# A change to a kernel

A Trainium2 kernel in raw Bass. Each change is traced through the code before it is run; then its result is given, and at the end why.

## The inputs

From the reference program:

~~~python
D_MODEL = 1024
BATCH = 1
SEQ = 256
DEPTH = 1
MIX_WIDTH = 512
N_BRANCH = 4
MLA_HEADS = 8
QK_NOPE = 64
QK_ROPE = 32
V_HEAD = 64
Q_LORA = 384
KV_LORA = 256
ROPE_THETA = 10000.0
Q_BLOCK = 128
POOL_WINDOWS = (2, 4, 8, 16)
POOL_GROUP = MIX_WIDTH // 4
SSD_HEADS = 8
SSD_HEADDIM = 64
SSD_GROUPS = 2
SSD_STATE = 64
SSD_CHUNK = 128
CONV_WIDTH = 4
SSD_XBC = SSD_HEADS * SSD_HEADDIM + 2 * SSD_GROUPS * SSD_STATE
LRU_BLOCKS = 8
LRU_BLOCK = MIX_WIDTH // LRU_BLOCKS
LRU_C = 8.0
D_FF = 4 * D_MODEL
PLE_DIM = 256
EPS = 1e-6
SPLIT_SIZES = (Q_LORA, KV_LORA, QK_ROPE,
               MIX_WIDTH,
               MIX_WIDTH, SSD_XBC, SSD_HEADS,
               MIX_WIDTH, MIX_WIDTH,
               N_BRANCH * D_MODEL)
IN_COLS = sum(SPLIT_SIZES)
DEPTH_2 = 2
HEAD_DIM = 64
N_HEADS = D_MODEL // HEAD_DIM
ATTN_WIDTH = N_HEADS * HEAD_DIM
ATTN_SCALE = HEAD_DIM ** -0.5
N_MIXERS = 4
ROW_CHUNK = 128
REL_BUCKETS = 32
REL_MAX_DIST = 2048
SB_CLIP = 60.0
NSA_KV_HEADS = 4
def setup_inputs(seed=0):
    out = dict(first_inputs(seed))
    for name, value in second_inputs(seed + 1).items():
        if name != "x":
            out[name + "_2"] = value
    return out
def setup_inputs(seed=0):
    import zlib
    import numpy as np
    out = dict(_drawn_inputs(seed))
    spreads = {}
    factors = {'q_norm': 8.0,
     'kv_norm': 2.879,
     'lru_b_a': 60.42,
     'lru_b_i': 30.833,
     'g_ple': 4.548,
     'rel_table_2': 6.982,
     'ln2_g_2': 8.77,
     'ln2_b_2': 11.67,
     'ssd_conv_b': 4.332}
    for name, (base, spread) in spreads.items():
        noise = np.random.default_rng([zlib.crc32(name.encode()), seed]).standard_normal(out[name].shape)
        drawn = base * np.exp(spread * noise) if base else spread * noise
        out[name] = jnp.asarray(drawn.astype(out[name].dtype))
    for name, factor in factors.items():
        out[name] = (out[name] * factor).astype(out[name].dtype)
    return out
~~~

## The kernel

This version passes the check below. Parts that the changes do not touch are left out, as marked.

~~~python
from contextlib import ExitStack
import numpy as np
import concourse.bass as bass
from concourse import mybir
F32 = mybir.dt.float32
BF16 = mybir.dt.bfloat16
F16 = mybir.dt.float16
I32 = mybir.dt.int32
U32 = mybir.dt.uint32
ALU = mybir.AluOpType
ACT = mybir.ActivationFunctionType
AX = mybir.AxisListType
P = 128
S = 256
T = S // P
D = 1024
KD = D // P
MIX = 512
KM = MIX // P
# ... lines 20 to 28 left out
NE = 16
# ... lines 30 to 36 left out
TURN_BANKS = {1: (0, 4), 2: (0, 4), 3: (4, 6), 4: (4, 6), 5: (6, 6), 6: (6, 6), 7: (6, 6)}
W_POW, A_POW = 2.0 ** 8, 2.0 ** 3
SUM_POW = W_POW * A_POW
MIX_POW = A_POW * 0.5 / SUM_POW
H_POW = 4.0
RING = 6
HALF = 2048
HIS = 4
FF0, DIL0, DOUT0, MOE0, SBI0, SBO0, MOE1 = 24, 43, 61, 63, 87, 93, 95
SLOTS = MOE1 + 24
def in_experts(n):
    return MOE0 <= n < SBI0 or MOE1 <= n < SLOTS
ORDER = ((0,), (1,), (2,), (8, 9), (10, 11), (4,), (12, 13), (5,), (14, 15), (6,), (7,), (3,))
# ... lines 50 to 70 stand in the diff
FILL_DVE = [(4 if n < 3 else 6) + sum(dve_fills(x) for x in FILL_ORDER[:n]) for n in FILL_AT]
# ... lines 72 to 77 stand in the diff
    r = UNITS[i][0][0]
    return r // 2 if raw(r) else r - 4
def few_before(i):
    return sum(j < i for j in FEW)
def first_unit(i):
    return UNITS[i][1] != 1
def singles_before(i):
    return sum(not is_pair(j) for j in range(i))
def up_halves(i):
    return [("up", r, b) for b in range(2) for r in UNITS[i][0]]
def down_halves(i):
    return [("down", r) for r in UNITS[i][0]]
FIRST_SINGLE = next(i for i in FEW if not is_pair(i))
EXPERT_HALVES = up_halves(0) + down_halves(0)
# ... lines 92 to 94 left out
EXPERT_AT = {x: i for i, x in enumerate(EXPERT_HALVES)}
RELEASES = up_halves(1) + down_halves(1)
for _i in range(2, NU + 2):
    _up = up_halves(_i) if _i < NU and UNITS[_i][1] != 0 else []
    _down = down_halves(_i - 2) if _i >= 4 and UNITS[_i - 2][1] != 0 else []
    RELEASES += _up[:1] + _down + _up[1:] if _i == NU - 1 else _up + _down
def half_shapes(n):
    if in_experts(n):
        n0 = MOE0 if n < SBI0 else MOE1
# ... lines 104 to 112 left out
def expert_key(h):
    n0 = MOE0 if h < 2 * SBI0 else MOE1
    return EXPERT_HALVES[h - 2 * n0] if in_experts(h // 2) else None
NH = 2 * SLOTS
HSHAPE = [s for n in range(SLOTS) for s in half_shapes(n)]
LAND_BY = [32 if h // 2 == 1 or (expert_key(h) and expert_key(h)[0] == "up") else 16 for h in range(NH)]
RELEASED = [h + 1 if not expert_key(h) else 2 * (MOE0 if h < 2 * SBI0 else MOE1) + RELEASES.index(expert_key(h)) + 1
            for h in range(NH)]
SLOT, SLOT_FREE, LANDED, HI_BUF, HI_FREE, SPLIT_NO = [], [], [], [], [], []
_slot, _landed, _hi = [0] * (RING + 3), [0] * (RING + 3), [0] * 8
for _h in range(NH):
    _key = expert_key(_h)
    _late = bool(_key) and _key[1] > 0
    if _key == EXPERT_HALVES[0]:
        _slot[RING + 2] = _h + RELEASES.index(up_halves(7)[-1]) + 1
    if _h < 2 * MOE0:
        _s, _b = _h % RING, _h % HIS
    else:
        _s = min(range(RING + (0 if not _late else 2 if _key == RELEASES[-1] else 3)), key=lambda s: (_slot[s], s))
        _b = min(range(8 if _late else 6), key=lambda b: (_hi[b], b))
    SLOT.append(_s)
    SLOT_FREE.append(_slot[_s])
# ... lines 135 to 144 stand in the diff
              ("ssd_conv_b", 6), ("ssd_norm", 4), ("lru_conv_w", 16), ("lru_conv_b", 4),
              ("lru_b_a", 4), ("lru_b_i", 4), ("lru_lambda", 4), ("g_mlp", 8), ("g_ple", 8), ("g_final", 8))
LN_ROWS = (("ln1_g_2", 0), ("ln1_b_2", 0), ("ln2_g_2", 0), ("ln2_b_2", 0), ("ln1_g_2", 1), ("ln1_b_2", 1))
PROW = {}
_at = 0
for _name, _n in PARAM_ROWS:
# ... lines 151 to 154 left out
def constants():
# ... lines 156 to 183 left out
    earlier = (np.arange(4)[:, None] > np.arange(4)[None, :]).astype(f).reshape(-1)
    e = np.arange(1, NE)
    rows = np.concatenate([inv, earlier, NE - 1 - e, 16 * S + e]).reshape(1, 62).repeat(P, 0).astype(f)
    return {"c_mats": mats, "c_band": band.astype(f), "c_onehot": onehot,
            "c_relmask": relmask.reshape(P, 3 * S), "c_rows": rows}
def build(nc, a, out):
    ctx = ExitStack()
    with ctx:
        sems = {}
        def sig(name):
            if name not in sems:
                sems[name] = ctx.enter_context(nc.semaphore(name))
            return sems[name]
# ... lines 197 to 211 left out
        ARENA = 24640
        arena = sb("arena", [P, ARENA])
        ps = ctx.enter_context(nc.psum_tensor("ps", [P, 8, 512], F32))
# ... lines 215 to 226 left out
        gates = take(T * 4 * D).rearrange("p (t n) -> p t n", t=T)
# ... lines 228 to 232 left out
        up = u_up.rearrange("p (t n) -> p t n", t=T)
# ... lines 234 to 245 left out
        half = lambda v: v.bitcast(F16)
# ... lines 247 to 356 left out
        y_hi, y_lo = (half(u_y[:, o:o + D // 2]) for o in (0, D // 2))
        x_rows = u_y.rearrange("p (b s) -> p b s", b=2)
        hT_hi, hT_lo = (half(take(DE)).rearrange("p (b n) -> p b n", b=2) for _ in range(2))
        hT_f = take(2 * DE).rearrange("p (b n) -> p b n", b=2)
        slot_of = half(take(T * D // 2)).rearrange("p (t s) -> p t s", t=T)
        tok16 = half(take(4 * S)).rearrange("p (c s) -> p c s", c=8)
        score, r_v, r_rank, r_cmp, r_gate = (take(T * NE) for _ in range(5))
        m16 = half(take(T * NE // 2))
        r_gs, r_gr, r_best = (take(8) for _ in range(3))
        r_den = take(4)
        r_cnt = take(3 * NE)
        r_key = take(2 * (NE - 1)).rearrange("p (a e) -> p a e", a=2)
        r_sorted = take(NE).rearrange("p (a k) -> p a k", a=2)
        r_perm = take((NE - 1) ** 2).rearrange("p (k e) -> p k e", e=NE - 1)
        r_pos = take(T * (NE - 1)).rearrange("p (t e) -> p t e", t=T)
        r_slot = take(T * 12).rearrange("p (t k) -> p t k", t=T)
        r_rank_gate = take(T * (NE - 1)).rearrange("p (t k) -> p t k", t=T)
        g_hi, g_lo = (half(take(T * 12 // 2)).rearrange("p (t k) -> p t k", t=T) for _ in range(2))
# ... lines 375 to 381 stand in the diff
        block = ctx.enter_context(nc.Block())
        EVAC, _n = [], {"A": 0, "D": 0}
        for e in "ADAADDAD" + "A" * 8:
            _n[e] += 1
            EVAC.append((sig("out_by_act" if e == "A" else "out_by_dve"), _n[e]))
        def dil_turned(m, i):
            eng, n = (("act", 1), ("dve", 1), ("act", 2), ("dve", 2), ("dve", 3), ("act", 3))[i]
# ... lines 389 to 399 left out
        def _(sp):
# ... lines 401 to 403 left out
            def halves(n, w, c0):
# ... lines 405 to 421 left out
            sp.dma_start(brow[:, :], bcast(a["p_brow"], 24 + NE)).then_inc(sig("ld_rows"), 16)
# ... lines 423 to 484 left out
            def gb(m):
                layer, name = m // 2, ("ln1", "ln2")[m % 2]
                sp.wait_ge(sig("x_full"), m + 1)
                if m == 0:
                    sp.wait_ge(sig("dil_pv"), KD)
                sp.dma_start(ln_gb[:, 0, :], bcast(a[name + "_g_2"], D, layer * D)).then_inc(sig("ld_gb"), 16)
                sp.dma_start(ln_gb[:, 1, :], bcast(a[name + "_b_2"], D, layer * D)).then_inc(sig("ld_gb"), 16)
            def experts(layer, n0, gains=None):
# ... lines 493 to 516 left out
                sp.wait_ge(sig("route_dve"), DVE_STEPS * layer + ROUTE_DVE["ids"])
# ... lines 518 to 603 left out
        def _(pe):
            def weights(h, later=0):
                pe.wait_ge(sig("w_lo"), SPLIT_NO[h] + later)
                return operands(h)
            def rounded(h, later=0):
                pe.wait_ge(sig("w_hi"), SPLIT_NO[h] + later)
                return operands(h)
            def rest_of(h, later=0):
                pe.wait_ge(sig("w_lo"), SPLIT_NO[h] + later)
            def transposes(i, src, chunks, sem_name, first_bank=4):
# ... lines 614 to 639 left out
            def gemm_tok(n, bank, cols, turn=None, mid=None):
                for b in range(2):
# ... lines 642 to 644 left out
                    for t in range(T):
                        hi, lo = slice(t * P, (t + 1) * P), slice(S + t * P, S + (t + 1) * P)
                        for k in range(4):
                            kk = 4 * b + k
# ... lines 649 to 652 left out
                    for t in range(T):
                        for k in range(4):
                            kk = 4 * b + k
# ... lines 656 to 660 left out
            def gemm_tiles(n, banks, ready, aT=act16, later=0, mid=None):
                for t in range(T):
                    hi, lo = slice(t * P, (t + 1) * P), slice(S + t * P, S + (t + 1) * P)
                    for s in range(2):
                        for b in range(2):
# ... lines 666 to 669 left out
                            for k in range(4):
                                kk = 4 * b + k
# ... lines 672 to 676 left out
                            for k in range(4):
                                kk = 4 * b + k
# ... lines 679 to 686 left out
            def gemm_T(n, bank, chunks, between=None):
                for b in range(2):
                    w_h, w_l = rounded(2 * n + b)
                    for v in (w_h, w_l):
                        if v is w_l:
                            rest_of(2 * n + b)
                        for c in range(chunks):
                            o, cols = (c % 2) * S, slice(c * P, (c + 1) * P)
                            for k in range(4):
                                kk = 4 * b + k
                                for u in (0, S) if v is w_h else (0,):
                                    ins = pe.matmul(ps[:, bank + c // 2, o:o + S], v[:, k, cols], act16[:, kk, u:u + S],
                                                    start=(v is w_h and kk + u + c % 2 == 0), stop=(v is w_l and kk == KD - 1),
                                                    skip_group_check=True)
# ... lines 701 to 723 left out
            for k in range(5):
                src, kk = (cq, k) if k < 3 else (ckv, k - 3)
# ... lines 726 to 746 left out
            for b, k0, kn in ((0, 0, 2), (1, 2, 1)):
                w_h, w_l = weights(10 + b)
                for t in range(T):
                    hi, lo = slice(t * P, (t + 1) * P), slice(S + t * P, S + (t + 1) * P)
                    for h in range(2):
                        c = slice(h * 384, (h + 1) * 384)
                        for k in range(kn):
                            for i, (u, v) in enumerate(((hi, w_h), (hi, w_l), (lo, w_h))):
                                ins = pe.matmul(ps[:, 4 + 2 * t + h, 0:384], cT[:, k0 + k, u], v[:, k, c],
                                                start=(k0 + k + i == 0), stop=(k0 + k == 2 and i == 2),
                                                skip_group_check=True)
# ... lines 758 to 890 left out
            def branch(i, yT, b, t):
                w_h, w_l = weights(2 * (18 + i) + b)
                hi, lo = slice(t * P, (t + 1) * P), slice(S + t * P, S + (t + 1) * P)
                for k in range(2):
                    kk = 2 * b + k
# ... lines 896 to 925 left out
            def split_T(n, aT, bank, ready, later=0):
                for b in range(2):
                    ready(b)
                    w_h, w_l = rounded(2 * n + b, later)
                    for c in range(4):
                        for k in range(4):
                            kk = 4 * b + k
# ... lines 933 to 935 left out
                    for c in range(4):
                        for k in range(4):
                            kk = 4 * b + k
# ... lines 939 to 941 left out
            def split_tile(t, ready):
                rows = act16.rearrange("p k (v t s) -> p k v t s", v=2, t=T)[:, :, :, t, :]
                for b in range(2):
                    ready(b)
                    w_h, w_l = operands(2 * FF0 + b) if t else weights(2 * FF0 + b)
                    for c in range(4):
                        to = ps[:, c, :].rearrange("p (v t s) -> p v t s", v=2, t=T)[:, :, t, :]
                        for k in range(4):
                            kk = 4 * b + k
                            cols = slice(c * P, (c + 1) * P)
                            pe.matmul(to, w_h[:, k, cols], rows[:, kk, :, :], start=(t == kk == 0), stop=False,
                                      skip_group_check=True)
# ... lines 954 to 970 left out
            def ff2(i, b, t, made=False):
                w_h, w_l = (operands if made else rounded)(2 * (FF0 + 8 + i) + b)
                for m, (u, v) in enumerate(((hid_hi, w_h), (hid_lo, w_h), (hid_hi, w_l))):
                    if m == 2 and not made:
                        rest_of(2 * (FF0 + 8 + i) + b)
                    for k in range(2):
                        kk = KM * i + 2 * b + k
# ... lines 978 to 1094 left out
            def last_values(s, bank, b):
                w_h, w_l = weights(2 * (DIL0 + 4 + s) + b, 24)
                for t in range(T):
                    hi, lo = slice(t * P, (t + 1) * P), slice(S + t * P, S + (t + 1) * P)
                    for k in range(4):
                        kk = 4 * b + k
# ... lines 1101 to 1121 left out
            def dil_o_ready(t, b):
                pe.wait_ge(sig("dil_lo"), KD // 2 * (b + 1))
            gemm_tiles(DOUT0, (0, 2), dil_o_ready, mid={(1, 0, 1): lambda: turn_tile(5, 0)})
            def experts(layer, n0, turn):
                def router(t):
                    for k in range(KD):
                        ins = pe.matmul(ps[:, 1, t * NE:(t + 1) * NE], rowsT[:, k, t * P:(t + 1) * P], router_w[:, k, :],
                                        start=(k == 0), stop=(k == KD - 1))
# ... lines 1130 to 1133 left out
                def gate_and_up(v, k):
                    return v.rearrange("p k n -> p (k n)").rearrange("p (a k n) -> p k a n", a=2, k=4)[:, k, :, :]
                def hidden_ready(i):
                    if is_pair(i):
                        pe.wait_ge(sig("moe_hT_hi"), NU * layer + i + 1)
                    else:
                        pe.wait_ge(sig("moe_hT"), singles_before(NU) * layer + singles_before(i) + 1)
                def up(i, part=(0, 1)):
                    ranks, t = UNITS[i]
                    bank = 4 + i % 2
                    if i >= 2:
                        hidden_ready(i - 2)
# ... lines 1146 to 1152 stand in the diff
                                kk = 4 * b + k
                                for j in range(2):
                                    ins = pe.matmul(ps[64 * j:64 * j + 64, bank, :], xg_f[:, kk, c + 64 * j:c + 64 * j + 64],
                                                    gate_and_up(w[j], k), start=(kk == 0), stop=(kk == KD - 1),
                                                    skip_group_check=True)
                                    if k == 3:
                                        ins.then_inc(sig("w_used"), 1)
                        return
                    if t is None:
                        if i == FIRST_SINGLE:
                            filled(15)
                        u, c = (xg_hi, xg_lo), slice(P * block_of(i), P * block_of(i) + P)
                    else:
                        u, c = (aT_hi, aT_lo), slice(P * t, P * t + P)
                    for b in part:
                        h = 2 * n0 + EXPERT_AT["up", ranks[0], b]
                        w_h, w_l = operands(h) if t == 1 else rounded(h)
                        for m, (x, w) in enumerate(((u[0], w_h), (u[1], w_h), (u[0], w_l))):
                            if m == 2 and t != 1:
                                rest_of(h)
                            for k in range(4):
                                kk = 4 * b + k
# ... lines 1175 to 1185 left out
                def down(i):
                    ranks, t = UNITS[i]
# ... lines 1188 to 1192 left out
                    if is_pair(i):
# ... lines 1194 to 1196 left out
                        for f in range(2):
                            for h in range(2):
                                for j in range(2):
                                    ins = pe.matmul(ps[64 * j:64 * j + 64, 6 + h, :],
                                                    hT_f[:, i % 2, f * P + 64 * j:f * P + 64 * j + 64],
                                                    w[j][:, f, h * 512:(h + 1) * 512], start=(f == 0), stop=(f == 1),
                                                    skip_group_check=True)
# ... lines 1204 to 1210 left out
                    bank, first = (6, True) if t is None else (2 * t, i < 2)
                    for m, (x, w) in enumerate(((hT_hi, w_h), (hT_lo, w_h), (hT_hi, w_l))):
                        if m == 2 and t != 1:
                            rest_of(2 * n0 + EXPERT_AT["down", ranks[0]])
                        for f in range(2):
                            c = slice(f * P, (f + 1) * P)
                            for h in range(2):
                                ins = pe.matmul(ps[:, bank + h, :], x[:, i % 2, c], w[:, f, h * 512:(h + 1) * 512],
                                                start=(first and f + m == 0), stop=(t is None and f == 1 and m == 2),
                                                skip_group_check=True)
# ... lines 1221 to 1231 left out
                        ins.then_inc(sig("w_used" if h else "first_tile"), 1)
                def token_tile(i, t, done=False):
                    for h in range(2):
                        for y in (y_hi, y_lo):
                            ins = pe.matmul(ps[:, 2 * t + h, :], tok16[:, block_of(i), t * P:(t + 1) * P],
                                            y[:, h * 512:(h + 1) * 512], start=False, stop=(done and y is y_lo),
                                            skip_group_check=True)
# ... lines 1239 to 1247 left out
                def counts():
                    pe.wait_ge(sig("x_full"), 1)
                    pe.wait_ge(sig("route_dve"), DVE_STEPS * layer + ROUTE_DVE["best"])
# ... lines 1251 to 1256 left out
                def filled(f):
                    pe.wait_ge(sig("route_act"), ACT_STEPS * layer + FILL_ACT[f])
                    pe.wait_ge(sig("route_dve"), DVE_STEPS * layer + FILL_DVE[f])
                def gather(f):
                    if f >= 2:
                        filled(f - 2 if f != 8 else 16)
                    pe.wait_ge(sig("route_dve"), DVE_STEPS * layer + ROUTE_DVE["pairs" if f < 8 else "slots"])
                    pe.wait_ge(sig("route_dve"), DVE_STEPS * layer + ROUTE_DVE["rows"])
# ... lines 1265 to 1270 left out
                def gather_gates():
                    filled(6)
                    pe.wait_ge(sig("route_dve"), DVE_STEPS * layer + ROUTE_DVE["gates"])
# ... lines 1274 to 1314 left out
                pe.wait_ge(sig("route_act"), ACT_STEPS * layer + ROUTE_ACT["scores"])
# ... lines 1316 to 1357 left out
            def sb_r(m):
                pe.wait_ge(sig("sb_sp"), m + 1)
                bank = 0 if m == H2 // 2 - 1 else 4
                if m and bank:
                    pe.wait_ge(sig("sb_d"), m)
                for j in range(2):
                    pe.matmul(ps[:, bank + j, 0:384], low, sb_l[m][:, j, :], start=True, stop=False,
                              skip_group_check=True)
                    ins = pe.matmul(ps[:, bank + j, P:S], ones, sb_l[m][:, j, S:384], start=False, stop=True,
                                    skip_group_check=True)
# ... lines 1368 to 1392 left out
            def sb_o_ready(t, b):
                pe.wait_ge(sig("sb_lo"), KD // 2 * (b + 1))
            gemm_tiles(SBO0, (0, 2), sb_o_ready, mid={(1, 0, 1): lambda: turn_tile(7, 0)})
            experts(1, MOE1, 7)
        def turned_tile(eng, copy, i, t, half, done, norm):
            eng.wait_ge(sig("xp_pe"), KD * i + 4 * t + 2 * half + 2)
# ... lines 1399 to 1404 left out
        def gains_of(layer):
            def gain(f):
                c = NPROW + 32 * layer + f % 8
                return pcol[:, c:c + 1], pcol[:, c + 8:c + 9]
            return gain
        @block.scalar
        def _(act):
            def copy(dst, src, scale=1.0, bias=None):
                if bias is not None:
                    return act.activation(dst, src, ACT.Identity, scale=scale, bias=bias)
                return act.activation(dst, src, ACT.Copy, scale=scale)
            def hi(h, used=0, turns=0):
# ... lines 1417 to 1420 left out
                copy(hi16(h)[:, 0:kn * c], slot(h)[:, 0:kn * c], W_POW).then_inc(sig("w_hi"), 1)
            def rounded(dst, first_bank, chunks, gains, done):
                for k in range(chunks):
                    ins = copy(dst[:, k, 0:S], ps[:, first_bank + k // 2, (k % 2) * S:(k % 2) * S + S],
                               pcols(gains, k) if gains else A_POW)
                ins.then_inc(sig(done), 1)
# ... lines 1427 to 1433 left out
            def tile_high(i, t, gains):
                for b in range(2):
                    src = ps[:, TURN_BANKS[i][t] + b, :].rearrange("p (k s) -> p k s", k=4)
                    dst = act16[:, 4 * b:4 * b + 4, t * P:(t + 1) * P]
                    act.wait_ge(sig("xp_pe"), KD * i + 4 * t + 2 * b + 2)
# ... lines 1439 to 1457 left out
            act.activation(rope_cs[:, 0, :, :], rope_tmp[:, 0, 0:32].rearrange("p (t f) -> p t f", t=T), ACT.Sin,
                           scale=0.5).then_inc(sig("sines"), 1)
            hi(4)
            act.wait_ge(sig("w_used"), 2)
            copy(cq, bank_pair(0, 384), 1.0 / SUM_POW).then_inc(sig("out_by_act"), 1)
# ... lines 1463 to 1465 left out
            copy(up, bank_pair(2, 512), 1.0 / SUM_POW).then_inc(sig("out_by_act"), 1)
            act.wait_ge(sig("cT_pe"), 1)
            for k in range(5):
                gain = pcols("q_norm", k) if k < 3 else pcols("kv_norm", k - 3)
# ... lines 1470 to 1474 left out
            act.activation(z_silu, bank_pair(3, 512), ACT.Silu, scale=1.0 / SUM_POW).then_inc(sig("out_by_act"), 1)
# ... lines 1476 to 1488 left out
            for t in range(T):
                src = ps[:, 4 + 2 * t:6 + 2 * t, :].rearrange("p b (h d) -> p (b h) d", h=4)
# ... lines 1491 to 1496 left out
            act.activation(lru_g, ps[:, 0:2, :].rearrange("p b (c s) -> p (b c) s", c=2), ACT.Gelu_apprx_tanh,
                           scale=1.0 / SUM_POW).then_inc(sig("out_by_act"), 1)
            act.wait_ge(sig("heads_pe"), 1)
            copy(qT[0:QKD, :, :], ps[0:QKD, 4:8, :].rearrange("p b (h s) -> p (b h) s", h=2)).then_inc(sig("heads"), 1)
# ... lines 1501 to 1510 left out
            copy(kT[0:QKD, :, :], ps[0:QKD, 4:8, :].rearrange("p b (h s) -> p (b h) s", h=2)).then_inc(sig("heads"), 1)
# ... lines 1512 to 1523 left out
            def xs_out():
                act.wait_ge(sig("xs_pe"), 1)
                copy(xs_tok, ps[:, 6:8, :]).then_inc(sig("xs_tok"), 1)
            def dm_exp(half):
                act.wait_ge(sig("dm"), half + 1)
# ... lines 1529 to 1577 left out
            act.activation(ydT[:, :, 0:S], lru_g, ACT.Copy, scale=A_POW).then_inc(sig("ydT_hi"), 1)
# ... lines 1579 to 1619 left out
            copy(bias_h, rel_spread[:, :, ::-1]).then_inc(sig("bias_h"), 1)
            tile_high(3, 1, "g_ple")
            def ple_gate(dst, src):
                act.activation(dst, src, ACT.Sigmoid, scale=1.0 / SUM_POW).then_inc(sig("ple_gate"), 1)
# ... lines 1624 to 1637 left out
            def qk_out(n0, s, g, keys, part):
                act.wait_ge(sig("w_used"), 2 * (n0 + s + 1) + g * 12)
# ... lines 1640 to 1660 left out
            def dil_back(m, i):
# ... lines 1662 to 1664 left out
                copy(e, ps[:, 5 + i % 2, 0:384]).then_inc(sig("dil_eT_act"), 1)
            def dil_spread(m):
# ... lines 1667 to 1669 left out
                copy(dil_o, ps[:, 7, S:2 * S]).then_inc(sig("dil_rc"), 1)
            def dil_high(m):
                act.wait_ge(sig("dil_o"), m + 1)
                copy(act16[:, m, 0:S], dil_o, A_POW).then_inc(sig("dil_hi"), 1)
# ... lines 1674 to 1678 left out
            dil_exp(0, 0, 1)
            dil_back(0, 0)
            for i in range(1, KD + 2):
                staged(i, (dil_spread, 2), (lambda m: dil_exp(m, 1, 0), 0), (lambda m: dil_back(m, 2), 1),
                       (lambda m: dil_exp(m, 1, 1), 0), (lambda m: dil_exp(m, 0, 0), 0), (lambda m: dil_exp(m, 0, 1), 0),
                       (dil_high, 2), (lambda m: dil_back(m, 5), 1), (lambda m: dil_back(m, 0), 0))
# ... lines 1685 to 1691 stand in the diff
                    for _ in range(n):
                        hi(halves[nth[0]])
                        nth[0] += 1
                def tile_rounded(t):
                    turned_tile(act, copy, turn, t, 0, "xp_act", 2 * layer)
                    act.wait_ge(sig("xp_dve"), 4 * turn + 2 * t + 2)
                    act.drain()
                    copy(aT_hi[:, :, t * P:(t + 1) * P], rowsT[:, :, t * P:(t + 1) * P], A_POW).then_inc(sig("aT_hi"), 1)
                hi(halves[0])
                hi(halves[1])
                tile_rounded(0)
                hi(halves[2])
                tile_rounded(1)
                act.wait_ge(sig("route_pe"), PE_STEPS * layer + ROUTE_PE["logits"])
                act.activation(score, ps[:, 1, 0:T * NE], ACT.Exp, scale=-1.0).then_inc(sig("route_act"), 1)
                def silu(i):
                    if UNITS[i][1] == 0:
                        act.wait_ge(sig("moe_up"), 4 * layer + sum(UNITS[j][1] == 0 for j in range(i + 1)))
# ... lines 1710 to 1716 stand in the diff
                def y_high(i):
                    act.wait_ge(sig("w_used"), RELEASED[2 * n0 + EXPERT_AT[down_halves(i)[-1]]])
                    copy(y_hi, ps[:, 6:8, :].rearrange("p b n -> p (b n)"), 1.0 if is_pair(i) else A_POW / SUM_POW)\
                        .then_inc(sig("moe_y_hi"), 1)
                def fills(which):
                    for f in which:
                        if not act_fills(f):
                            continue
# ... lines 1725 to 1731 stand in the diff
                            ins = copy(xg_hi[:, f - 8, :], x_rows[:, f % 2, :], A_POW)
                        else:
                            c = 4 if f == FILL_PAIRS else 0
                            ins = copy(tok16[:, c:c + 2, :].rearrange("p c s -> p (c s)"), src, SUM_POW / A_POW)
                        ins.then_inc(sig("route_act"), 1)
                silu(0)
                copy(x_hi, x_norm[:, :, :]).then_inc(sig("route_act"), 1)
# ... lines 1739 to 1744 left out
                for i in range(2, NU - 1):
                    splits(SPLIT_EARLY.get(i, 0))
# ... lines 1747 to 1751 left out
                    splits(SPLIT_LATE.get(i, 0))
# ... lines 1753 to 1765 left out
            for t in range(T):
# ... lines 1767 to 1769 left out
                copy(sbq16[:, :, t * P:(t + 1) * P], actT[:, :, t * P:(t + 1) * P], A_POW).then_inc(sig("aT_hi"), 1)
# ... lines 1771 to 1783 left out
            def sb_high(m):
                act.wait_ge(sig("sb_pv"), m + 1)
                copy(act16[:, m, 0:S], ps[:, 6 + m % 2, 0:S], A_POW).then_inc(sig("sb_hi"), 1)
# ... lines 1787 to 1803 left out
        def _(dve):
            def scaled(dst, src, scale, bias=None):
                if bias is not None:
                    return dve.tensor_scalar(dst, src, scale, bias, ALU.mult, ALU.add)
                return dve.tensor_scalar(dst, src, scale, None, ALU.mult)
            def lo(h, more=0):
                kn, c = HSHAPE[h]
                dve.wait_ge(sig("w_hi"), SPLIT_NO[h] + more)
# ... lines 1812 to 1817 left out
            def remainders(dst, first_bank, chunks, gains, rounded, done):
                dve.wait_ge(sig(rounded), 1)
# ... lines 1820 to 1828 left out
            def tile_low(i, t, gains):
                for b in range(2):
                    src = ps[:, TURN_BANKS[i][t] + b, :].rearrange("p (k s) -> p k s", k=4)
                    rows = act16[:, 4 * b:4 * b + 4, :]
# ... lines 1833 to 1884 left out
            for t in range(T):
                dve.wait_ge(sig("rstd_ready"), t + 1)
                scaled(x_norm[:, t, :], x_norm[:, t, :], rstd[:, t:t + 1]).then_inc(sig(f"xn{t}_ready"), 1)
# ... lines 1888 to 1951 left out
            def conv_in(dst, first_bank, done=None):
                dve.wait_ge(sig("w_used"), done)
                scaled(dst[:, 0:2, :], ps[:, first_bank, :].rearrange("p (c s) -> p c s", c=2), 1.0 / SUM_POW)
                scaled(dst[:, 2, :], ps[:, first_bank + 1, 0:S], 1.0 / SUM_POW).then_inc(sig("out_by_dve"), 1)
# ... lines 1956 to 2053 left out
            def decay(half):
                dve.wait_ge(sig("cum_pe"), half + 1)
                dve.drain()
                for j in range(4):
                    h = 4 * half + j
                    src = ps[:, 6 + j // 2, (j % 2) * S:(j % 2) * S + S]
# ... lines 2060 to 2062 left out
            def decay_cb(half):
                dve.wait_ge(sig("dm_exp"), half + 1)
# ... lines 2065 to 2156 left out
            for i, b in enumerate((1, 2, 0, 3)):
# ... lines 2158 to 2180 left out
                if i == 0:
                    dve.drain()
                    dve.wait_ge(sig("ydT_hi"), 1)
                    dve.scalar_tensor_tensor(out=ydT[:, :, S:2 * S], in0=lru_g, scalar=A_POW, in1=ydT[:, :, 0:S],
                                             op0=ALU.mult, op1=ALU.subtract).then_inc(sig("ydT"), 1)
# ... lines 2186 to 2297 left out
            def values_out(n0, g):
                for t in range(T):
                    if t == 0:
                        dve.wait_ge(sig("first_tile"), (4 if n0 == DIL0 else 10) + g)
                    else:
                        dve.wait_ge(sig("w_used"), 2 * (n0 + 2) + g * 12)
# ... lines 2304 to 2358 left out
            def dil_low(m):
                dve.wait_ge(sig("dil_hi"), m + 1)
                dve.scalar_tensor_tensor(out=act16[:, m, S:2 * S], in0=dil_o, scalar=A_POW, in1=act16[:, m, 0:S],
                                         op0=ALU.mult, op1=ALU.subtract).then_inc(sig("dil_lo"), 1)
# ... lines 2363 to 2401 left out
            def norm_sums(t):
# ... lines 2403 to 2405 left out
                dve.tensor_scalar(ms[:, t:t + 1], bn_mv[:, t, 1:2], LN_EPS * SUM_POW * SUM_POW, None, ALU.add)\
# ... lines 2407 to 2412 left out
            def ranks_of_four(v, n, rank):
                rows = [P, n, 4, 4]
                above, equal = r_above[:, 0:n, :, :], r_equal[:, 0:n, :, :]
                dve.tensor_tensor(above, v.unsqueeze(2).broadcast_to(rows), v.unsqueeze(3).broadcast_to(rows), ALU.is_gt)
                dve.tensor_tensor(equal, v.unsqueeze(2).broadcast_to(rows), v.unsqueeze(3).broadcast_to(rows), ALU.is_ge)
                dve.drain()
                dve.tensor_tensor(equal, equal, earlier4.unsqueeze(1).broadcast_to(rows), ALU.mult)
                dve.drain()
                dve.tensor_tensor(above, above, equal, ALU.max)
                dve.drain()
                dve.tensor_reduce(rank, above, AX.X, ALU.add)
# ... lines 2424 to 2430 stand in the diff
                    for _ in range(n):
                        lo(halves[nth[0]])
                        nth[0] += 1
                def tile_turned(t):
                    turned_tile(dve, scaled, turn, t, 1, "xp_dve", m)
                def tile_rest(t):
                    c = slice(t * P, (t + 1) * P)
                    dve.wait_ge(sig("aT_hi"), 4 * layer + t + 1)
                    dve.scalar_tensor_tensor(out=aT_lo[:, :, c], in0=rowsT[:, :, c], scalar=A_POW, in1=aT_hi[:, :, c],
                                             op0=ALU.mult, op1=ALU.subtract).then_inc(sig("aT_lo"), 1)
                lo(halves[0])
                lo(halves[1])
# ... lines 2443 to 2465 left out
                dve.wait_ge(sig("route_act"), ACT_STEPS * layer + ROUTE_ACT["scores"])
# ... lines 2467 to 2487 left out
                def gates():
# ... lines 2489 to 2509 left out
                def rank_matrix():
                    n = NE - 1
                    dve.tensor_copy(r_cnt[:, NE:3 * NE - 1], ps[:, 7, NE:3 * NE - 1])
                    for i, k in enumerate((slice(0, 7), slice(7, n))):
                        rows = [P, 7 + i, n]
# ... lines 2515 to 2546 left out
                def weigh(i):
                    ranks, t = UNITS[i]
                    dve.wait_ge(sig("moe_silu"), NU * layer + i + 1)
                    if t is None:
                        g = r_few[:, block_of(i):block_of(i) + 1]
                    elif ranks[0] == 0:
                        g = r_gate[:, NE * t:NE * t + 1]
                    else:
                        g = r_rank_gate[:, t, ranks[0] - 1:ranks[0]]
                    dve.scalar_tensor_tensor(out=h_tok[:, i % 2, :], in0=ps[:, 4 + i % 2, DE:2 * DE], scalar=g,
                                             in1=e_silu[:, i % 2, :], op0=ALU.mult, op1=ALU.mult).then_inc(sig("moe_h"), 1)
                def h_low(i):
                    if is_pair(i):
                        return
                    dve.wait_ge(sig("moe_hT_hi"), NU * layer + i + 1)
                    dve.tensor_tensor(hT_lo[:, i % 2, :], ps[:, 4 + i % 2, 0:DE], hT_hi[:, i % 2, :], ALU.subtract)\
                        .then_inc(sig("moe_hT"), 1)
                def y_low(i):
                    dve.wait_ge(sig("moe_y_hi"), len(FEW) * layer + few_before(i) + 1)
                    dve.scalar_tensor_tensor(out=y_lo, in0=ps[:, 6:8, :].rearrange("p b n -> p (b n)"),
                                             scalar=1.0 if is_pair(i) else A_POW / SUM_POW, in1=y_hi, op0=ALU.mult,
                                             op1=ALU.subtract).then_inc(sig("moe_y_lo"), 1)
                def fills(which):
                    for f in which:
                        if not dve_fills(f):
                            continue
# ... lines 2573 to 2587 stand in the diff
                        ins.then_inc(sig("route_dve"), 1)
                expert_ids()
                gates()
                weigh(0)
                weigh(1)
                rank_matrix()
                h_low(0)
# ... lines 2595 to 2597 left out
                dve.wait_ge(sig("route_act"), ACT_STEPS * layer + ROUTE_ACT["rows"])
                dve.tensor_tensor(x_lo, x_norm[:, :, :], x_hi, ALU.subtract).then_inc(sig("route_dve"), 1)
# ... lines 2600 to 2605 left out
                for i in range(2, NU - 1):
                    splits(SPLIT_EARLY.get(i, 0))
# ... lines 2608 to 2677 left out
            def sb_rest(m):
                dve.wait_ge(sig("sb_r"), m + 1)
                bank = 0 if m == H2 // 2 - 1 else 4
                dve.tensor_tensor(sb_z[m], sb_z[m], ps[:, bank:bank + 2, 0:384], ALU.subtract).then_inc(sig("sb_d"), 1)
            def sb_low(m):
                dve.wait_ge(sig("sb_hi"), m + 1)
                dve.scalar_tensor_tensor(out=act16[:, m, S:2 * S], in0=ps[:, 6 + m % 2, 0:S], scalar=A_POW,
                                         in1=act16[:, m, 0:S], op0=ALU.mult, op1=ALU.subtract).then_inc(sig("sb_lo"), 1)
# ... lines 2686 to 2707 left out
def kernel(**inputs):
# ... lines 2709 to 2713 left out
    rows = [np.asarray(inputs[n]).reshape(-1, P) for n, _ in PARAM_ROWS]
# ... lines 2715 to 2728 left out
~~~

## The check

Each version is built for the chip and then run in the instruction-level simulator with its race detector on. The run must end, and the outputs must be finite and agree with the reference within bounds. A version can fail by a data race, a semaphore race, a deadlock, NaN or inf, wrong values, a read of memory that it has not written, or a refusal by the build. The simulator fills memory that was never written with NaN and refuses most reads of bytes that still belong to an earlier tile.

## Change 1, to the kernel above

~~~diff
--- before.py
+++ after.py
@@ -50,21 +50,21 @@
 UNITS = [(ranks, t) for ranks in ORDER for t in (range(T) if ranks[0] < 4 else (None,))]
 NU = len(UNITS)
 FEW = [i for i in range(NU) if UNITS[i][1] is None]
-SPLIT_EARLY = {2: 1, 3: 1, 7: 2, 12: 1, 14: 1}
-SPLIT_LATE = {2: 1, 4: 1, 9: 2, 11: 2, 12: 1, 13: 2, 14: 1}
-SPLIT_LAST = {9: 1, 11: 1, 13: 1}
+SPLIT_EARLY = {2: 1, 3: 1, 4: 1, 5: 1, 6: 1, 7: 2, 12: 1, 14: 1}
+SPLIT_LATE = {2: 1, 4: 1, 5: 1, 6: 2, 9: 2, 11: 2, 12: 1, 13: 2, 14: 1}
+SPLIT_LAST = {6: 2, 9: 1, 11: 1, 13: 1}
 ROUTE_PE = {"logits": 1, "counts": 2}
 ROUTE_ACT = {"scores": 1, "rows": 2}
-ROUTE_DVE = {"best": 1, "ids": 2, "pairs": 3, "rows": 4, "slots": 6, "gates": 7}
+ROUTE_DVE = {"best": 1, "ids": 2, "pairs": 3, "rows": 4, "slots": 7, "gates": 8}
 FILL_GATES, FILL_PAIRS, FILL_SINGLES = 16, 17, 18
 FILLS_UP = {2: (2,), 3: (4,), 4: (6,), 5: (8,), 6: (12,), 10: (18,)}
 FILLS_TURN = {2: (3,), 3: (5,), 4: (7,), 5: (9,), 6: (13,)}
 FILLS_DOWN = {4: (16,), 5: (10, 11), 6: (14, 15), 7: (17,)}
 FILL_ORDER = (*range(8), FILL_GATES, *range(8, 16), FILL_PAIRS, FILL_SINGLES)
 def act_fills(f):
-    return f % 2 == 0 if f < 8 else f != FILL_GATES
+    return f != FILL_GATES
 def dve_fills(f):
-    return f >= 8 or f % 2 == 1
+    return f >= 0
 FILL_AT = [FILL_ORDER.index(f) + 1 for f in range(19)]
 FILL_PE = [2 + n for n in FILL_AT]
 FILL_ACT = [2 + sum(act_fills(x) for x in FILL_ORDER[:n]) for n in FILL_AT]
@@ -72,6 +72,10 @@
 PE_STEPS, ACT_STEPS, DVE_STEPS = FILL_PE[-1], FILL_ACT[-1], FILL_DVE[-1]
 def raw(r):
     return r >= 8
+def split_up(i):
+    return UNITS[i][0] in ((8, 9), (10, 11))
+def split_half(key):
+    return not raw(key[1]) or (key[0] == "up" and key[1] < 12)
 def is_pair(i):
     return len(UNITS[i][0]) == 2
 def block_of(i):
@@ -135,10 +139,10 @@
     _slot[_s] = RELEASED[_h]
     _landed[_s] += LAND_BY[_h]
     LANDED.append(_landed[_s])
-    SPLIT_NO.append((SPLIT_NO[-1] if SPLIT_NO else 0) + (not _late or not raw(_key[1])))
+    SPLIT_NO.append((SPLIT_NO[-1] if SPLIT_NO else 0) + (not _late or split_half(_key)))
     HI_BUF.append(_b)
     HI_FREE.append(_hi[_b])
-    if not _late or not raw(_key[1]):
+    if not _late or split_half(_key):
         _hi[_b] = RELEASED[_h]
 C_Q, C_KV, C_POOL, C_Z, C_XBC, C_DT, C_LG, C_LX, C_GATE = 0, 384, 672, 1184, 1696, 2464, 2472, 2984, 3496
 PARAM_ROWS = (("g_mix", 8), ("q_norm", 3), ("kv_norm", 2), ("pool_scale", 4), ("ssd_conv_w", 24),
@@ -375,7 +379,8 @@
         r_few = take(8)
         assert at[0] <= 9216
         xg_hi, xg_lo = (half(arena[:, o:o + 2048]).rearrange("p (k s) -> p k s", k=KD) for o in (12288, 14336))
-        xg_f = arena[:, 16384:20480].rearrange("p (k s) -> p k s", k=KD)
+        xp_hi, xp_lo = (half(arena[:, o:o + 1024]).rearrange("p (k s) -> p k s", k=KD) for o in (16384, 17408))
+        xg_f = arena[:, 18432:20480].rearrange("p (k s) -> p k s", k=KD)
         rowsT = arena[:, 12288:12288 + KD * S].rearrange("p (k s) -> p k s", k=KD)
         x_hi, x_lo = (half(actw[:, o:o + D]).rearrange("p (t n) -> p t n", t=T) for o in (0, D))
         rel_dram = nc.dram_tensor("rel_rows_dram", [H2, 384], F32, kind="Internal").ap()
@@ -1146,7 +1151,24 @@
                     if is_pair(i):
                         if i == FEW[0]:
                             filled(7)
-                        c = 128 * (block_of(i) - 4)
+                        c = 128 * ((block_of(i) - 4) % 2)
+                        if split_up(i):
+                            for b in range(2):
+                                hs = [2 * n0 + EXPERT_AT["up", r, b] for r in ranks]
+                                w = [rounded(h) for h in hs]
+                                for m, x in enumerate((xp_hi, xp_lo, xp_hi)):
+                                    if m == 2:
+                                        for h in hs:
+                                            rest_of(h)
+                                    for k in range(4):
+                                        kk = 4 * b + k
+                                        for j in range(2):
+                                            ins = pe.matmul(ps[64 * j:64 * j + 64, bank, :], x[:, kk, c + 64 * j:c + 64 * j + 64],
+                                                            gate_and_up(w[j][m // 2], k), start=(kk + m == 0),
+                                                            stop=(kk == KD - 1 and m == 2), skip_group_check=True)
+                                            if m == 2 and k == 3:
+                                                ins.then_inc(sig("w_used"), 1)
+                            return
                         for b in range(2):
                             w = [loaded(2 * n0 + EXPERT_AT["up", r, b]) for r in ranks]
                             for k in range(4):
@@ -1685,7 +1707,7 @@
                 if i == 3:
                     hi(2 * MOE0 - 1)
             def experts(layer, n0, turn):
-                halves = [h for h in range(2 * n0, 2 * n0 + 3 * NE) if not raw(expert_key(h)[1])]
+                halves = [h for h in range(2 * n0, 2 * n0 + 3 * NE) if split_half(expert_key(h))]
                 nth = [3]
                 gain = gains_of(layer)
                 def splits(n):
@@ -1710,7 +1732,7 @@
                     else:
                         act.wait_ge(sig("w_used"), RELEASED[2 * n0 + EXPERT_AT[up_halves(i)[-1]]])
                     act.activation(e_silu[:, i % 2, :], ps[:, 4 + i % 2, 0:DE], ACT.Silu,
-                                   scale=1.0 if is_pair(i) else 1.0 / SUM_POW).then_inc(sig("moe_silu"), 1)
+                                   scale=1.0 if is_pair(i) and not split_up(i) else 1.0 / SUM_POW).then_inc(sig("moe_silu"), 1)
                 def h_high(i):
                     act.wait_ge(sig("moe_hT_pe"), NU * layer + i + 1)
                     copy((hT_f if is_pair(i) else hT_hi)[:, i % 2, :], ps[:, 4 + i % 2, 0:DE]).then_inc(sig("moe_hT_hi"), 1)
@@ -1725,7 +1747,9 @@
                         act.wait_ge(sig("route_pe"), PE_STEPS * layer + FILL_PE[f])
                         src = ps[:, 6 + f % 2 if f < 16 else 6, :]
                         if f < 8:
-                            ins = copy(xg_f[:, f, :], src, *gain(f))
+                            copy(x_rows[:, f % 2, :], src, *gain(f))
+                            act.drain()
+                            ins = copy(xp_hi[:, f, :], x_rows[:, f % 2, 0:S], A_POW)
                         elif f < 16:
                             copy(x_rows[:, f % 2, :], src, *gain(f))
                             act.drain()
@@ -2424,7 +2448,7 @@
                 dve.drain()
             def experts(layer, n0, turn):
                 m, out = 2 * layer, (DOUT0, SBO0)[layer]
-                halves = [h for h in range(2 * n0, 2 * n0 + 3 * NE) if not raw(expert_key(h)[1])]
+                halves = [h for h in range(2 * n0, 2 * n0 + 3 * NE) if split_half(expert_key(h))]
                 nth = [3]
                 gain = gains_of(layer)
                 def splits(n):
@@ -2573,15 +2597,20 @@
                         dve.wait_ge(sig("route_pe"), PE_STEPS * layer + FILL_PE[f])
                         src = ps[:, 6 + f % 2, :]
                         if f < 8:
-                            ins = scaled(xg_f[:, f, :], src, *gain(f))
+                            dve.wait_ge(sig("route_act"), ACT_STEPS * layer + FILL_ACT[f])
+                            dve.tensor_copy(xg_f[:, f, :], x_rows[:, f % 2, S:2 * S])
+                            ins = dve.scalar_tensor_tensor(out=xp_lo[:, f, :], in0=x_rows[:, f % 2, 0:S], scalar=A_POW,
+                                                           in1=xp_hi[:, f, :], op0=ALU.mult, op1=ALU.subtract)
                         elif f < 16:
                             dve.wait_ge(sig("route_act"), ACT_STEPS * layer + FILL_ACT[f])
                             ins = dve.scalar_tensor_tensor(out=xg_lo[:, f - 8, :], in0=x_rows[:, f % 2, :], scalar=A_POW,
                                                            in1=xg_hi[:, f - 8, :], op0=ALU.mult, op1=ALU.subtract)
                         elif f == FILL_GATES:
                             dve.tensor_scalar(r_few[:, 0:4], ps[:, 6, 0:40:13], A_POW / SUM_POW, None, ALU.mult)
-                            dve.tensor_scalar(r_few[0:64, 4:8], ps[0:64, 6, 52:95:14], A_POW, None, ALU.mult)
-                            ins = dve.tensor_scalar(r_few[64:P, 4:8], ps[64:P, 6, 53:96:14], A_POW, None, ALU.mult)
+                            for j in range(2):
+                                r = slice(64 * j, 64 * j + 64)
+                                dve.tensor_scalar(r_few[r, 4:6], ps[r, 6, 52 + j:67 + j:14], A_POW / SUM_POW, None, ALU.mult)
+                                ins = dve.tensor_scalar(r_few[r, 6:8], ps[r, 6, 80 + j:95 + j:14], A_POW, None, ALU.mult)
                         else:
                             c = 6 if f == FILL_PAIRS else 2
                             ins = scaled(tok16[:, c:c + 2, :].rearrange("p c s -> p (c s)"), ps[:, 7, :], SUM_POW / A_POW)
~~~

### Trace

1. The hunks in order.
 - The `SPLIT_*` tables schedule more splits, `ROUTE_DVE` "slots" and "gates" go to 7 and 8, and both engines now take every f < 8.
 - `split_up` and `split_half` are new.
 - `SPLIT_NO` and `_hi` now count the up halves of ranks 8 to 11.
 - Arena 16384:20480 becomes `xp_hi`, `xp_lo` and a smaller `xg_f`.
 - `up` gets a three-product path into bank 4 + i%2.
 - Both `halves` lists use `split_half`.
 - The `silu` scale changes.
 - The ACT fill f < 8 goes through `x_rows`, the DVE fill f < 8 makes `xg_f` and `xp_lo`, and `r_few` columns 4:6 get another factor.

2. Unit numbers. Ranks 0, 1, 2 give units 0 to 5, then 6=(8,9), 7=(10,11), 8=(4), 9=(12,13), 10=(5), 11=(14,15), 12=(6), 13=(7), and 14, 15=(3). So NU=16 and FEW=6..13. `block_of` gives 4, 5, 6, 7 for the pairs.

3. Do all halves get split? Formerly 24 halves per layer were split: 3 first, 6+10+3=19 in the tables, so 2 on unprinted lines. Now there are 24+8=32. EARLY sums to 9, LATE to 13 and LAST to 5, which is 27. 3+2+27=32, and the keys lie in 2..14, so the counts agree. Both engines filter with the same `split_half`, and `SPLIT_NO` uses the same rule.

4. Route counts. DVE posts best, ids, pairs and rows (4), then fills 0 and 1 (5, 6), then slots=7 and gates=8. `FILL_DVE` for n=3 is 6+3=9, the next value. The totals are 6+19=25 for DVE and 2+18=20 for ACT, which are `FILL_DVE[-1]` and `FILL_ACT[-1]`, so layer 1 offsets hold. For f=16 the values are DVE 15 and ACT 10, and DVE alone does that fill.

5. Arena bytes. `xp_hi` is 1024 fp32 words = 2048 fp16 = 8x256. `xp_lo` is the same from 17408. `xg_f` is 2048 words = 8x256 from 18432. None overlap, and all lie in the old `xg_f` range. `rowsT` ends at 14336. Blocks 4, 5 give c=0, 128 in `xp`; blocks 6, 7 give c=0, 128 in `xg_f`. The fills put gathered columns 0:256 into `xp` and 256:512 into `xg_f`, so every read column has a writer.

6. Is `x_rows` overwritten while DVE still reads it? ACT fill 2 waits for gather 2, which runs `filled(0)`, a wait on DVE fill 0 as well. Fill 8 reuses row 0 after fill 6; `gather(8)` calls `filled(16)`, and DVE reaches 16 after 6. `gather(9)` calls `filled(7)`. `x_rows` shares `u_y` with `y_hi` and `y_lo`; `y_high` first runs for a FEW unit, whose down comes after fills 14 and 15 at i=6. In layer 1, ACT fill 0 follows a PE gather that comes after layer 0's `token_tile` reads; the Trainium skill's tensor engine page says matmuls complete in program order. Other uses of `u_y` are left out.

7. Same-engine dependences. ACT writes `x_rows`, drains, then reads it for `xp_hi`, and the increment is on that last copy. DVE waits `FILL_ACT[f]` before reading either. The DVE `tensor_copy` to `xg_f` carries no increment, but the following instruction on the FIFO does. The Trainium skill's PSUM page calls the ScalarE and VectorE queues strict FIFO, and its overview of VectorE says the next op does not start until the pipe empties; the increment therefore covers the copy. The two DVE operations do not depend on each other.

8. PE reads of `xp_hi`, `xp_lo` and `xg_f`: unit 6 executes `filled(7)`, covering all eight fills on both engines, and later pairs follow on the same queue.

9. Split matmul. `w[j]` is the pair from `rounded`, and m//2 is 0, 0, 1, giving hi·hi, lo·hi, hi·lo; `rest_of` precedes m=2. `start=(kk + m == 0)` is true once per j. Does the j=1 start erase j=0's bits? j=0 writes partitions 0-63 and j=1 writes 64-127, disjoint quadrants, and the skill's PSUM page limits the clear to the quadrants written. Both operands are fp16, the output is 2x256=512 fp32 columns, one bank.

10. Releases. `w_used` rises at m=2, k=3 for j=0 then j=1, for b=0 then b=1: four per unit, in the order of `up_halves`. Each comes after the last read of its half. `silu` waits for the last of them, so the bank is complete.

11. Values. Bank = SUM_POW x product; `silu` now uses 1/SUM_POW for units 6 and 7. `weigh` multiplies the up side by `r_few`, now gate·A_POW/SUM_POW, so h is A_POW·h as for the raw pairs, and `down` and `y_high` (scale 1.0) stay right. Indices: 52+j:67+j:14 gives 52, 66 or 53, 67; 80+j:95+j:14 gives 80, 94 or 81, 95. These are the old columns.

12. Can the splits deadlock? Cumulative after each iteration: before the loop 5, i=2: 7, i=3: 8, i=4: 10, i=5: 12, i=6 early: 13, i=6 end: 17, i=7 early: 19. Unit 6 needs at most 13, unit 7 needs 17, and rank 4's ups need 19. By early at 6, which precedes `silu(6)`, 13 are done, so unit 6 has its last half in time.

13. Do those splits find free buffers? Relative releases are 1-3 rank 0, 4-5 rank 1 up, 6-7 rank 2 up, 8 rank 1 down, 9-12 unit 6, 13-16 unit 7, 17 rank 2 down. Assuming the stream follows unit order (lines 92 to 94 are left out), the first five late splits take old buffers. Rank 2 down takes the one freed at 1, unit 6 those freed at 2, 3, 4, 5, and unit 7 those freed at 6, 7, 8, 9. Release 9 comes from up(6), whose inputs are complete by early 6; the second of the two LAST splits needs it after that. Slots were chosen by the same unchanged rule. With downs 8 and 9 interposed, unit 7's slots would be freed at 8 to 11, again no later than up(6). No cycle appears in the printed order.

14. Do the new DVE waits on ACT for f < 8 form a cycle? Fills 2 to 7 sit in the UP and TURN places where fills 8, 9, 12, 13 already use this handshake. `gather(f)` needs only fill f-2. Fills 0 and 1 are called on left-out lines; the printed neighbours show `weigh(0)`, `weigh(1)` and the "rows" step before them on DVE, so ACT's hidden-state work should not need a later DVE step.

15. Forecast. No fault follows from the printed lines. The riskiest new access is the early write of `x_rows` over `u_y`, closed between fills by `filled(f - 2)` and against `y_high` by the fill schedule. The remaining risk is split timing on unprinted lines. The version should pass.

Verdict before the run: it passes the check (chance of passing: 82 in 100).

### Result

The version passed the check. It also gave the right result on a Trainium2 chip.

## Why change 1 passed

A near version failed with a data race:

~~~text
PsumBankConflict: PSUM bank conflict (core 0): Activation READ(ps) and the earlier DVE READ(ps) both use PSUM bank 6, partitions 0-31, and nothing orders them: the earlier instruction is DVE instruction #744 and engine Activation is only synchronized with DVE instructions through #739.
[cut]
~~~

From that version to this one:

~~~diff
--- before.py
+++ after.py
@@ -1748,5 +1748,5 @@
                         src = ps[:, 6 + f % 2 if f < 16 else 6, :]
                         if f < 8:
-                            copy(x_rows[:, f % 2, 0:S], src[:, 0:S], *gain(f))
+                            copy(x_rows[:, f % 2, :], src, *gain(f))
                             act.drain()
                             ins = copy(xp_hi[:, f, :], x_rows[:, f % 2, 0:S], A_POW)
@@ -2598,6 +2598,6 @@
                         src = ps[:, 6 + f % 2, :]
                         if f < 8:
-                            scaled(xg_f[:, f, :], src[:, S:2 * S], *gain(f))
                             dve.wait_ge(sig("route_act"), ACT_STEPS * layer + FILL_ACT[f])
+                            dve.tensor_copy(xg_f[:, f, :], x_rows[:, f % 2, S:2 * S])
                             ins = dve.scalar_tensor_tensor(out=xp_lo[:, f, :], in0=x_rows[:, f % 2, 0:S], scalar=A_POW,
                                                            in1=xp_hi[:, f, :], op0=ALU.mult, op1=ALU.subtract)
~~~

The easiest place to break is the shared fill. With `act_fills` and `dve_fills` both true for f < 8, each gathered bank `6 + f % 2` feeds two engines. In this version only ACT reads it, with `copy(x_rows[:, f % 2, :], src, *gain(f))`. For f < 8 the DVE branch never uses its own `src`. It waits for `ACT_STEPS * layer + FILL_ACT[f]` and then takes both column halves from SBUF `x_rows`. ACT's increment is on the `xp_hi` copy, which comes after the PSUM read and an `act.drain()`.

The near version split the bank by columns. ACT read `src[:, 0:S]`, and DVE ran `scaled(xg_f[:, f, :], src[:, S:2 * S], *gain(f))` before that wait, ordered only behind the PE. The message reports an Activation READ and an earlier DVE READ of bank 6, partitions 0-31, with nothing ordering them. DVE #744 is likely that `scaled` at an even f. Disjoint columns do not help. The rule, given by the message and by the skill's PSUM page, is that two engines may not use one bank and quadrant unordered, reads against reads included. The PSUM page adds that such a collision raises an error and mostly returns wrong data on the chip; the near version on a chip is not run.

The trace in hindsight. The forecast was right, but it did not weigh the place where the near version broke. Step 7 came closest: it noted that DVE "waits `FILL_ACT[f]` before reading either". It never asked which engines read PSUM bank `6 + f % 2`, and step 15 called the `x_rows` write over `u_y` the riskiest access.
Step 7, "the next op does not start until the pipe empties": the same page says that a next op that is not held starts earlier.
Step 14, "`gather(f)` needs only fill f-2": printed `gather` also waits for "pairs" and "rows".
Steps 3, 6, 12, 13 and 14 rested partly on left-out lines. The clean run settles for this program that the splits and buffers cause no deadlock or race; it does not show that the stream order assumed in step 13 is the real one.

To carry over. When a change makes two engines share the work on one PSUM result, check that their accesses to that bank and quadrant are ordered, reads and disjoint columns included, or let one engine read it and pass the data on through SBUF behind a wait.
